# A change to a kernel

A Trainium2 kernel in raw Bass. Each change is traced through the code before it is run; then its result is given, and at the end why.

## The inputs

From the reference program:

~~~python
D_MODEL = 2048
BATCH = 1
SEQ = 256
DEPTH = 1
DEC_BATCH = 8
DEC_SEQ = 16
PAST_LEN = 512
CHUNK = 64
CONV_WIDTH = 4
RMS_EPS = 1e-6
SSM_INNER = D_MODEL
SSM_HEAD_DIM = 64
SSM_HEADS = SSM_INNER // SSM_HEAD_DIM
SSM_GROUPS = 4
SSM_HEADS_PER_GROUP = SSM_HEADS // SSM_GROUPS
SSM_STATE = 128
SSM_CONV_DIM = SSM_INNER + 2 * SSM_GROUPS * SSM_STATE
LRU_WIDTH = D_MODEL
LRU_BLOCKS = 16
LRU_BLOCK_WIDTH = LRU_WIDTH // LRU_BLOCKS
LRU_C = 8.0
N_EXPERT_GROUPS = 4
EXPERTS_PER_GROUP = 8
N_EXPERTS = N_EXPERT_GROUPS * EXPERTS_PER_GROUP
TOP_K = 2
EXPERT_FF = D_MODEL // 4
MOE_BLOCK = 256
PLE_DIM = 256
OFF_Z = SSM_INNER
OFF_XBC = OFF_Z + SSM_CONV_DIM
OFF_DT = OFF_XBC + SSM_HEADS
OFF_GY = OFF_DT + LRU_WIDTH
OFF_XL = OFF_GY + LRU_WIDTH
OFF_GM = OFF_XL + D_MODEL
IN_DIM = OFF_GM + D_MODEL
kernel_name = 'hybrid_ssd_rglru_hiermoe_stream_step'
~~~

The reference program's inputs, by name, type and shape:

~~~text
x_prompt: float32 [1, 256, 2048]
x_sample: float32 [8, 16, 2048]
state_ssm: float32 [1, 8, 32, 64, 128]
state_ssm_conv: float32 [1, 8, 3, 3072]
state_lru: float32 [1, 8, 2048]
state_lru_conv: float32 [1, 8, 3, 2048]
p_prompt: float32 [1, 1, 256, 256]
p_sample: float32 [1, 8, 16, 256]
g_mix: float32 [1, 2048]
w_in: float32 [1, 2048, 13344]
conv_m_w: float32 [1, 4, 3072]
conv_m_b: float32 [1, 3072]
dt_bias: float32 [1, 32]
a_log: float32 [1, 32]
d_skip: float32 [1, 32]
g_ssm: float32 [1, 2048]
w_out_m: float32 [1, 2048, 2048]
conv_r_w: float32 [1, 4, 2048]
conv_r_b: float32 [1, 2048]
w_lru_a: float32 [1, 16, 128, 128]
b_lru_a: float32 [1, 2048]
w_lru_x: float32 [1, 16, 128, 128]
b_lru_x: float32 [1, 2048]
lru_lambda: float32 [1, 2048]
w_out_r: float32 [1, 2048, 2048]
w_o: float32 [1, 2048, 2048]
g_ffn: float32 [1, 2048]
w_router_group: float32 [1, 2048, 4]
b_router_group: float32 [1, 4]
w_router_expert: float32 [1, 2048, 32]
b_router_expert: float32 [1, 32]
w_exp_gate: float32 [1, 32, 2048, 512]
w_exp_up: float32 [1, 32, 2048, 512]
w_exp_down: float32 [1, 32, 512, 2048]
g_ple: float32 [1, 2048]
w_ple_gate: float32 [1, 2048, 2048]
w_ple: float32 [1, 256, 2048]
g_final: float32 [2048]
~~~

## The kernel

This version passes the check below. Parts that the changes do not touch are left out, as marked.

~~~python
import concourse.bass as bass
from concourse import mybir
from contextlib import ExitStack
PARAM_DMAS, CONSTS = 13, 14
SSD_LINKS, LRU_LINKS = 50, 24
D = 2048
KC = D // 128
SEQ, NSEQ, SLEN = 256, 8, 16
T = SEQ + NSEQ * SLEN
NT = T // 128
HEADS, HP, NST, GROUPS = 32, 64, 128, 4
HPG = HEADS // GROUPS
XBC = D + 2 * GROUPS * NST
TAPS = 4
HIST = TAPS - 1
PADDED = HIST + SEQ + NSEQ * (HIST + SLEN)
CONV = PADDED - HIST
S0 = SEQ + HIST
SPAD = SLEN + HIST
OFF_Z, OFF_X = 0, D
OFF_B, OFF_C = OFF_X + D, OFF_X + D + GROUPS * NST
OFF_DT = OFF_X + XBC
OFF_GY = OFF_DT + HEADS
OFF_XL = OFF_GY + D
OFF_GM = OFF_XL + D
OFF_GR = OFF_GM + D
EG, EPG = 4, 8
NE = EG * EPG
FF = D // 4
FC = FF // 128
SLOTS = 64
PASSES = T // SLOTS
PAIRS = NE // 2
PLE = 256
EPS = 1e-6
SLAB = 256
SLABF = KC * SLAB
BIG = 1.0e30
P_GMIX, P_GFFN, P_GPLE, P_GSSM = 0, 16, 32, 48
P_BA, P_BX, P_LAM, P_CB = 64, 80, 96, 112
P_CW = 152
P_CR = P_CW + TAPS * 24
P_ROWS = P_CR + TAPS * 16
NCONV = 40
C_DT, C_CUM, C_DD, C_DDF = 0, 3, 6, 9
def hybrid_stream_step(nc, a, outs, scr):
    fp32, i32 = mybir.dt.float32, mybir.dt.int32
    ALU, ACT, AX = mybir.AluOpType, mybir.ActivationFunctionType, mybir.AxisListType
    ds = bass.ds
# ... lines 50 to 52 left out
    with ctx:
        arena = ctx.enter_context(nc.sbuf_tensor("arena", [128, 53200], fp32))
        banks = [ctx.enter_context(nc.psum_tensor(f"bank{i}", [128, 512], fp32)) for i in range(8)]
        def sem(name):
            return ctx.enter_context(nc.semaphore(name))
        class Region:
            def __init__(self, start, size):
                self.at, self.end = start, start + size
            def take(self, n, parts=128):
                self.at += n
                assert self.at <= self.end, (self.at, self.end)
                return arena[0:parts, self.at - n:self.at]
        def v3(ap, x):
            return ap.rearrange("p (x y) -> p x y", x=x)
        RING, RA, RY, RH, RT = 0, 6 * SLABF, 6 * SLABF + 6144, 6 * SLABF + 2 * 6144, 6 * SLABF + 3 * 6144
        slot = [arena[:, s * SLABF:(s + 1) * SLABF] for s in range(6)]
        slab = [v3(s, KC) for s in slot]
        xnT = v3(arena[:, RA:RA + 6144], KC)
        x_res = v3(arena[:, RA:RA + 6144], NT)
        Y = v3(arena[:, RY:RY + 6144], KC)
        H = v3(arena[:, RH:RH + 6144], KC)
        x_in = v3(arena[:, RH:RH + 6144], NT)
        hist_rows = arena[0:NSEQ * HIST, RY:RY + XBC + D]
        keep = Region(RT, 4040)
        ident = keep.take(128)
        ones = keep.take(128)
        before = keep.take(128)
        causal = v3(keep.take(256), 2)
        stream_of = keep.take(NSEQ)
        pcol = keep.take(384)
        convmem = v3(keep.take(NCONV * 27), NCONV)
        tokcol = v3(keep.take(10 * HEADS), 10)
        lru_h0 = v3(keep.take(128), NSEQ)
# ... lines 86 to 90 left out
        sm = keep.take(256)
# ... lines 92 to 109 left out
        BT, CT = rh.take(T), rh.take(T)
# ... lines 111 to 116 left out
        rl = Region(3 * SLABF, 3 * SLABF)
        xl, gy, lr, li, la_, lt = (v3(rl.take(4 * T), 4) for _ in range(6))
        lw = v3(slot[2][:, 0:1024], 8)
        rm = Region(3 * SLABF, SLABF)
        sg_m, sg_r, t_m, t_r = ([rm.take(T) for _ in range(2)] for _ in range(4))
        rd = Region(3 * SLABF, SLABF)
        dtT, dA, cumT, ddT, dtmp, dtmp2, rmask = (rd.take(T, 32) for _ in range(7))
        ddfT = rd.take(128, 32)
        dcol = rd.take(8, 32)
        w_dt = v3(slot[5][:, 512:512 + KC * HEADS], KC)
        nrm = [slot[4][:, 0:D], slot[4][:, D:2 * D]]
        prow = v3(slot[5][:, 0:384], 3)
        consts_ready = sem("consts_ready")
        params_in = sem("params_in")
        setup_in = sem("setup_in")
        x_loaded = [sem(f"x_loaded{t}") for t in range(NT)]
        ptr_done = sem("ptr_done")
        hist_T, hist_evac = sem("hist_T"), sem("hist_evac")
        n_sq, n_ms, n_rt, n_scaled = sem("n_sq"), sem("n_ms"), sem("n_rt"), sem("n_scaled")
        n_tr, n_evac = sem("n_tr"), sem("n_evac")
        dt_loaded, dt_done, dt_step, dt_act = sem("dt_loaded"), sem("dt_done"), sem("dt_step"), sem("dt_act")
        dt_tr, cum_stored = sem("dt_tr"), sem("cum_stored")
# ... lines 139 to 160 left out
        L = v3(rr.take(NT * 36), NT)
# ... lines 162 to 205 left out
        def staging(n):
            return xtok[n - NT] if NT <= n < 2 * NT else nrm[n % 2]
        def cols(w, at):
            return w[0, :, ds(at, SLAB)].rearrange("(k p) c -> p k c", p=128)
        class Chain:
            def __init__(self, eng, s):
                self.eng, self.s, self.base, self.k = eng, s, 0, 0
            def __call__(self, ins):
                self.k += 1
                ins.then_inc(self.s, 1)
                self.eng.wait_ge(self.s, self.base + self.k)
            def loop(self, i, per):
                self.start = self.base + self.k
                self.base, self.k = self.start + i * per, 0
            def end(self, trips, per):
                assert self.k == per, self.k
                self.base, self.k = self.start + trips * per, 0
        def ridx_col(k, t):
            return ridx[:, k * NT + t:k * NT + t + 1]
        def spread(ap, n):
            return ap.unsqueeze(len(ap.shape)).broadcast_to(list(ap.shape) + [n])
        def spread_mid(ap, n):
            return ap.unsqueeze(1).broadcast_to([ap.shape[0], n] + list(ap.shape[1:]))
        def streams(ap):
            return ap[:, SEQ:T].rearrange("p (b t) -> p b t", t=SLEN)
        def pstreams(ap):
            return ap[:, S0:PADDED].rearrange("p (b t) -> p b t", t=SPAD)
        lru_rows = slot[5][:, 1536:1664]
        tail_rows = arena[0:27, 4 * SLABF:4 * SLABF + NCONV * 128]
        ss_c, ms_c, rt_c, rstd_c = 128, 140, 152, 164
        lam_s = 176
        wait_stop = sem("wait_stop")
        block = ctx.enter_context(nc.Block())
        @block.sync
        def _(sp):
            for t in range(NT):
                src = a["x_prompt"][0, t * 128:(t + 1) * 128, :] if t < 2 else a["x_sample"].rearrange("b s d -> (b s) d")
                sp.dma_start(x_in[:, t, :], src).then_inc(x_loaded[t], 16)
            sp.dma_start(w_dt, w_in[0, :, OFF_DT:OFF_DT + HEADS].rearrange("(k p) c -> p k c", p=128)).then_inc(dt_loaded, 16)
            sp.wait_ge(params_in, 16 * PARAM_DMAS)
            def load_slab(parity, w, at, used, count):
                sp.wait_ge(used, count)
                sp.sem_inc(wait_stop, 1)
                sp.dma_start(slab[parity], cols(w, at)).then_inc(slab_loaded[parity], 16)
            with sp.Fori(0, GROUPS) as g:
                sp.wait_ge(proj_done, 10 * g + 1)
                for n, off in enumerate((OFF_B, OFF_C)):
                    sp.dma_start(slab[2][:, :, n * 128:(n + 1) * 128],
                                 w_in[0, :, ds(g * NST + off, NST)].rearrange("(k p) c -> p k c", p=128)).then_inc(side_loaded, 16)
                load_slab(0, w_in, g * 512 + OFF_X, proj_done, 10 * g + 1)
                load_slab(1, w_in, g * 512 + OFF_X + SLAB, proj_done, 10 * g + 2)
                sp.wait_ge(cum_stored, 16)
                sp.wait_ge(dt_tr, 1)
                sp.wait_ge(y_done, 4 * g + 1)
                sp.wait_ge(y_mm, 4 * g + 1)
                sp.dma_start(decay, acum_d[ds(g * HPG, HPG), :].partition_broadcast(128)).then_inc(cum_loaded, 16)
                for half in range(2):
                    sp.dma_start(growth[half * 64:(half + 1) * 64, :, :],
# ... lines 264 to 267 left out
            with sp.Fori(0, GROUPS) as g:
# ... lines 269 to 272 left out
                for n, name in enumerate(("w_lru_a", "w_lru_x")):
                    sp.dma_start(lw[:, 4 * n:4 * n + 4, :], a[name][0, ds(g * 4, 4), :, :].rearrange("n k j -> k n j")).then_inc(side_loaded, 16)
                load_slab(0, w_in, g * 512 + OFF_GY, proj_done, 8 * g + 44)
                load_slab(1, w_in, g * 512 + OFF_GY + SLAB, proj_done, 8 * g + 46)
# ... lines 277 to 288 left out
            def load_expert(e, n):
                for i, (dst, name) in enumerate(((w_gate, "w_exp_gate"), (w_up, "w_exp_up"), (w_down, "w_exp_down"))):
                    sp.wait_ge(e_step, n * 4 + (1, 2, 4)[i])
                    sp.dma_start(dst, a[name][0, ds(e, 1), :, :].rearrange("o (k p) c -> p (o k) c", p=128)).then_inc(ew_loaded[i], 16)
            sp.wait_ge(wo_mm, 27)
            sp.wait_ge(mix_done, KC + 2)
# ... lines 295 to 317 left out
        @block.gpsimd
        def _(pool):
            pool.memset(slot[5][:, 0:384], 0.0).then_inc(consts_ready, 1)
            pool.memset(ident, 0.0).then_inc(consts_ready, 1)
            pool.memset(ones, 1.0).then_inc(consts_ready, 1)
            pool.memset(convmem[:, :, 0:HIST], 0.0).then_inc(consts_ready, 1)
            pool.wait_ge(consts_ready, 4)
            pool.affine_select(out=ident, in_=ident, compare_op=ALU.not_equal, fill=1.0, base=0,
                               pattern=[[-1, 128]], channel_multiplier=1).then_inc(consts_ready, 1)
            pool.affine_select(out=before, in_=ones, compare_op=ALU.is_gt, fill=0.0, base=0,
                               pattern=[[1, 128]], channel_multiplier=-1).then_inc(consts_ready, 1)
            pool.affine_select(out=causal[:, 0, :], in_=ones, compare_op=ALU.is_ge, fill=0.0, base=0,
                               pattern=[[1, 128]], channel_multiplier=-1).then_inc(consts_ready, 1)
            pool.affine_select(out=stream_of, in_=ones[:, 0:NSEQ], compare_op=ALU.is_ge, fill=0.0, base=0,
                               pattern=[[-SLEN, NSEQ]], channel_multiplier=1).then_inc(consts_ready, 1)
            pool.wait_ge(consts_ready, 8)
            pool.affine_select(out=stream_of, in_=stream_of, compare_op=ALU.is_ge, fill=0.0, base=SLEN - 1,
                               pattern=[[SLEN, NSEQ]], channel_multiplier=-1).then_inc(consts_ready, 1)
            pool.affine_select(out=v3(causal[:, 1, :], NSEQ), in_=v3(causal[:, 0, :], NSEQ), compare_op=ALU.is_ge,
                               fill=0.0, base=0, pattern=[[-SLEN, NSEQ], [0, SLEN]], channel_multiplier=1).then_inc(consts_ready, 1)
            pool.memset(rmask, 1.0).then_inc(consts_ready, 1)
            pool.wait_ge(consts_ready, 11)
            pool.memset(rmask[:, 0:SEQ].rearrange("p (c t) -> p c t", t=128)[:, :, 0:1], 0.0).then_inc(consts_ready, 1)
            pool.memset(rmask[:, SEQ:T].rearrange("p (c t) -> p c t", t=SLEN)[:, :, 0:1], 0.0).then_inc(consts_ready, 1)
            pool.iota(iota64, pattern=[[1, 64]], base=0, channel_multiplier=0, allow_small_or_imprecise_dtypes=True).then_inc(consts_ready, 1)
            assert CONSTS == 14
            pool.dma_start(hist_rows[:, 0:XBC], a["state_ssm_conv"][0].rearrange("b k c -> (b k) c")).then_inc(setup_in, 16)
            pool.dma_start(hist_rows[:, XBC:XBC + D], a["state_lru_conv"][0].rearrange("b k c -> (b k) c")).then_inc(setup_in, 16)
            pool.dma_start(sm[:, 0:128], a["state_lru"][0].rearrange("b (c p) -> (b c) p", p=128)).then_inc(setup_in, 16)
            pool.dma_start(dcol[:, 0:1], a["dt_bias"].rearrange("o h -> h o")).then_inc(setup_in, 16)
            pool.dma_start(dcol[:, 1:2], a["a_log"].rearrange("o h -> h o")).then_inc(setup_in, 16)
            for half in range(2):
                pool.dma_start(dskip[half * 64:(half + 1) * 64, :],
                               a["d_skip"][0].rearrange("(c h) -> h c", h=2)[half].partition_broadcast(64),
                               allow_slow_non_contiguous=True).then_inc(setup_in, 16)
            pool.wait_ge(dt_step, 3)
            pool.dma_start(acum_d, cumT).then_inc(cum_stored, 16)
            def load_h0(jj, parity):
                pool.dma_start(h0[parity], a["state_ssm"][0].rearrange("b (c h) p n -> (h p) c b n", h=2)[:, ds(jj, 1)].rearrange("q o b n -> q (o b) n")
                               ).then_inc(h0_loaded[parity], 16)
            pool.wait_ge(dt_tr, 1)
            for j in range(2):
                load_h0(j, j)
            def store_h(jj, parity):
                pool.wait_ge(hn_done, jj + 2)
                pool.dma_start(ssm_s[0].rearrange("b (c h) p n -> (h p) c b n", h=2)[:, ds(jj, 1)].rearrange("q o b n -> q (o b) n"),
                               h0[parity]).then_inc(hn_stored, 16)
                pool.wait_ge(hn_stored, jj * 16 + 16)
# ... lines 366 to 383 left out
            pool.iota(ie32, pattern=[[1, NE]], base=0, channel_multiplier=0, allow_small_or_imprecise_dtypes=True).then_inc(consts_ready, 1)
            pool.iota(ir32, pattern=[[-1, NE]], base=100, channel_multiplier=0, allow_small_or_imprecise_dtypes=True).then_inc(consts_ready, 1)
            pool.wait_ge(pass_ready, 1)
            n_pass = pool.value_load(npass_i[0:1, 0:1], min_val=1, max_val=PASSES)
# ... lines 388 to 398 left out
        def _(act):
            A = nc.scalar.activation
# ... lines 401 to 406 left out
            n = 0
            def rows(src, at, count):
                done = 0
                while done < count:
                    r = at + done
                    m = min(count - done, 128 - r % 128)
                    act.dma_start(prow[r % 128:r % 128 + m, r // 128, :], src[done:done + m, :]).then_inc(params_in, 16)
                    done += m
                    nonlocal n
                    n += 1
            r16 = lambda ap: ap.rearrange("o (c p) -> (o c) p", p=128)
            act.wait_ge(consts_ready, 1)
            for name, at in (("g_mix", P_GMIX), ("g_ffn", P_GFFN), ("g_ple", P_GPLE), ("g_ssm", P_GSSM),
                             ("b_lru_a", P_BA), ("b_lru_x", P_BX), ("lru_lambda", P_LAM)):
                rows(r16(a[name]), at, 16)
            rows(r16(a["conv_m_b"]), P_CB, 24)
            rows(r16(a["conv_r_b"]), P_CB + 24, 16)
            rows(a["conv_m_w"].rearrange("o k (c p) -> (o k c) p", p=128), P_CW, 96)
            rows(a["conv_r_w"].rearrange("o k (c p) -> (o k c) p", p=128), P_CR, 64)
            assert n == PARAM_DMAS, n
            def square_tile(n, src):
                if n in (NT - 1, 3 * NT - 1):
                    act.wait_ge(n_tr, 4 * (n - 1))
                A(staging(n), src, ACT.Square, accum_out=sm[:, ss_c + n:ss_c + n + 1]).then_inc(n_sq, 1)
                act.wait_ge(n_ms, n + 1)
                A(sm[:, rt_c + n:rt_c + n + 1], sm[:, ms_c + n:ms_c + n + 1], ACT.Sqrt).then_inc(n_rt, 1)
            for t in range(NT):
                act.wait_ge(x_loaded[t], 16)
                square_tile(t, x_in[:, t, :])
            act.wait_ge(consts_ready, CONSTS)
            act.wait_ge(setup_in, 16 * 7)
            act.wait_ge(dt_step, 1)
            A(dA, dtmp2, ACT.Exp).then_inc(dt_act, 1)
            A(dcol[:, 2:3], dcol[:, 1:2], ACT.Exp).then_inc(dt_act, 1)
            act.wait_ge(dt_step, 2)
            A(ddT, cumT, ACT.Ln).then_inc(dt_act, 1)
            act.wait_ge(dt_step, 4)
            A(ddT, ddT, ACT.Exp).then_inc(dt_act, 1)
            A(dcol[:, 4:5], cumT[:, SEQ - 1:SEQ], ACT.Exp).then_inc(dt_act, 1)
            for b in range(2):
                act.wait_ge(hist_T, b + 1)
                A(convmem[:, 20 * b:20 * b + 20, HIST:27], v3(banks[6 + b][:, 0:480], 20), ACT.Copy).then_inc(hist_evac, 1)
            act.wait_ge(hist_T, 3)
            A(lru_h0, v3(banks[3][:, 0:128], NSEQ), ACT.Copy).then_inc(hist_evac, 1)
            act.wait_ge(dt_step, 6)
            A(sm[:, lam_s + 16:lam_s + 32], sm[:, lam_s:lam_s + 16], ACT.Exp).then_inc(dt_act, 1)
            act.wait_ge(dt_step, 7)
            A(sm[:, lam_s + 48:lam_s + 64], sm[:, lam_s + 32:lam_s + 48], ACT.Ln).then_inc(dt_act, 1)
            def to_padded(n, nconv, m):
                act.wait_ge(proj_done, n + 3)
                act.wait_ge(conv_done, nconv + 1)
                bank, r = banks[m % 2], raw[m % 2]
                A(r[:, HIST:S0], bank[:, 0:SEQ], ACT.Copy)
                A(pstreams(r)[:, :, HIST:SPAD], streams(bank[:, 0:T]), ACT.Copy).then_inc(proj_free, 1)
            with act.Fori(0, GROUPS) as g:
                conv_out = [BT, CT] + [xsT[:, j, :] for j in range(4)]
                def silu(m):
                    act.wait_ge(conv_done, 6 * g + m + 3)
                    c = acc[m % 2]
                    A(conv_out[m][:, 0:SEQ], c[:, 0:SEQ], ACT.Silu)
                    A(streams(conv_out[m]), pstreams(c)[:, :, 0:SLEN], ACT.Silu).then_inc(silu_done, 1)
# ... lines 468 to 480 left out
                act.wait_ge(hT0_done, g + 1)
                A(hT0, banks[7][:, :], ACT.Copy).then_inc(hT0_evac, 1)
                act.wait_ge(pst_done, g + 1)
                act.wait_ge(pst_stored, 16 * g + 1)
# ... lines 485 to 546 left out
            with act.Fori(0, n_pass) as p:
                act.wait_ge(comb_done, p * (2 * NT) + 2 * NT + 1)
                with act.Fori(0, PAIRS) as q:
                    for x in range(2):
                        E = p * NE + 2 * q + x
# ... lines 552 to 580 left out
            act.wait_ge(tails_stored, 96)
            act.wait_ge(pst_stored, 16 * GROUPS + 1)
            act.wait_ge(hn_stored, 16 * KC)
        @block.vector
        def _(dve):
            V = nc.vector
            link = Chain(dve, dch)
            TT, TS, STT = V.tensor_tensor, V.tensor_scalar, V.scalar_tensor_tensor
# ... lines 589 to 598 left out
            def norm_tile(n, src, gain, dst, t):
                dve.wait_ge(n_sq, n + 1)
                TS(sm[:, ms_c + n:ms_c + n + 1], sm[:, ss_c + n:ss_c + n + 1], 1.0 / D, EPS, ALU.mult, ALU.add).then_inc(n_ms, 1)
                dve.wait_ge(n_rt, n + 1)
                rstd = sm[:, rstd_c + n:rstd_c + n + 1]
                link(V.reciprocal(rstd, sm[:, rt_c + n:rt_c + n + 1]))
                TS(staging(n), src, rstd, None, ALU.mult).then_inc(n_scaled, 1)
                for b in range(4):
                    dve.wait_ge(n_tr, 4 * n + b + 1)
                    TT(dst[:, 4 * b:4 * b + 4, t * 128:(t + 1) * 128], v3(banks[b][:, :], 4),
                       spread(pcol[:, gain + 4 * b:gain + 4 * b + 4], 128), ALU.mult).then_inc(n_evac, 1)
            dve.wait_ge(ptr_done, 1)
            link(V.tensor_copy(pcol, banks[6][:, 0:384]))
            for t in range(NT):
                norm_tile(t, x_in[:, t, :], P_GMIX, xnT, t)
            dve.wait_ge(dt_done, 1)
            dve.wait_ge(setup_in, 16 * 7)
            dve.wait_ge(consts_ready, CONSTS)
            link(TS(dtmp, banks[4][0:HEADS, 0:T], dcol[:, 0:1], None, ALU.add))
            STT(dtmp2, dtmp, -1.0, dtmp, ALU.mult, ALU.min).then_inc(dt_step, 1)
            dve.wait_ge(dt_act, 2)
            TS(cumT, dA, 1.0, None, ALU.add).then_inc(dt_step, 1)
            dve.wait_ge(dt_act, 3)
            link(TS(cumT, cumT, 1.0, 1e-30, ALU.subtract, ALU.max))
            link(V.reciprocal(cumT, cumT))
# ... lines 624 to 636 left out
            link(TT(ddT, ddT, dtT, ALU.mult))
            TS(ddfT, ddT[:, 0:128], dcol[:, 4:5], None, ALU.mult).then_inc(dt_step, 1)
            lam = pcol[:, P_LAM:P_LAM + 16]
            l0, l1, l2, l3 = (sm[:, lam_s + 16 * i:lam_s + 16 * i + 16] for i in range(4))
            STT(l0, lam, -1.0, lam, ALU.mult, ALU.min).then_inc(dt_step, 1)
            dve.wait_ge(dt_act, 6)
            TS(l2, l1, 1.0, None, ALU.add).then_inc(dt_step, 1)
            dve.wait_ge(dt_act, 7)
            link(TS(l2, l2, 1.0, 1e-30, ALU.subtract, ALU.max))
            link(V.reciprocal(l2, l2))
            link(TT(l1, l1, l2, ALU.mult))
            link(TT(l3, l3, l1, ALU.mult))
            link(TS(l0, lam, -1.0, 0.0, ALU.mult, ALU.max))
            link(TT(l0, l0, l3, ALU.add))
            link(TS(lam_c, l0, -8.0, None, ALU.mult))
            dve.wait_ge(dt_tr, 1)
            link(V.tensor_copy(tokcol, v3(banks[5][:, 0:320], 10)))
            def conv(nproj, nconv, m, c, tap, out):
                r, o = raw[m % 2], acc[m % 2]
                V.tensor_copy(r[:, 0:HIST], convmem[:, c, 0:HIST])
                link(V.tensor_copy(pstreams(r)[:, :, 0:HIST], convmem[:, c, HIST:27].rearrange("p (b t) -> p b t", t=HIST)))
                dve.wait_ge(proj_free, nproj + 3)
                if out is None:
                    dve.wait_ge(silu_done, nconv + 1)
                op = TS(o[:, 0:CONV], r[:, 0:CONV], tap(0), pcol[:, ds(c + P_CB, 1)], ALU.mult, ALU.add)
                V.tensor_copy(convmem[:, c, 0:HIST], r[:, SEQ:S0])
                V.tensor_copy(convmem[:, c, HIST:27].rearrange("p (b t) -> p b t", t=HIST), pstreams(r)[:, :, SLEN:SPAD])
                link(op)
                for k in range(1, TAPS - 1):
                    link(STT(o[:, 0:CONV], r[:, k:k + CONV], tap(k), o[:, 0:CONV], ALU.mult, ALU.add))
                k = TAPS - 1
                if out is None:
                    STT(o[:, 0:CONV], r[:, k:k + CONV], tap(k), o[:, 0:CONV], ALU.mult, ALU.add).then_inc(conv_done, 1)
                else:
                    STT(out[:, 0:SEQ], r[:, k:k + SEQ], tap(k), o[:, 0:SEQ], ALU.mult, ALU.add)
                    STT(streams(out), pstreams(r)[:, :, HIST:SPAD], tap(k), pstreams(o)[:, :, 0:SLEN], ALU.mult, ALU.add).then_inc(conv_done, 1)
            with dve.Fori(0, GROUPS) as g:
                link.loop(g, SSD_LINKS)
                dve.wait_ge(cum_loaded, 48 * g + 48)
                for t in range(NT):
                    d = decay[:, :, t * 128:(t + 1) * 128]
                    op = TT(d, d, spread(tokcol[:, C_CUM + t, ds(g * HPG, HPG)], 128), ALU.subtract)
                    op = link(op)
                TS(decay, decay, 0.0, None, ALU.min).then_inc(seg_ready, 1)
                for m in range(6):
                    c = (g + 16, g + 20, 4 * g, 4 * g + 1, 4 * g + 2, 4 * g + 3)[m]
                    conv(10 * g + m, 6 * g + m, m, c, lambda k: pcol[:, ds(c + (P_CW + 24 * k), 1)], None)
                dve.wait_ge(aux_done, 5 * g + 1)
                TT(cbm[:, 0:2, :], v3(banks[2][:, 0:256], 2), spread_mid(causal[:, 0, :], 2), ALU.mult)
                link(TT(cbm[:, 2, :], banks[2][:, 256:384], causal[:, 1, :], ALU.mult))
                dve.wait_ge(aux_done, 5 * g + 2)
                link(V.tensor_copy(Btok, v3(banks[3][:, 0:384], 3)))
                link(TT(Bseg, spread_mid(Btok[:, 2, :], NSEQ), spread(stream_of, NST), ALU.mult))
# ... lines 690 to 712 left out
                    dve.wait_ge(st_mm, 4 * g + j + 1)
                    link(TT(hb, hb, spread(dec, NST), ALU.mult))
                    TT(hb[:, 0:4, :], hb[:, 0:4, :], v3(banks[6][:, :], 4), ALU.add)
                    TT(hb[:, 4:8, :], hb[:, 4:8, :], v3(banks[7][:, :], 4), ALU.add).then_inc(hn_done, 1)
                    dve.wait_ge(y_act, 4 * g + j + 1)
                    link(TT(ss_acc, ss_acc, ysq[j % 2], ALU.add))
                link.end(GROUPS, SSD_LINKS)
            dve.wait_ge(hn_stored, 16 * KC)
            dve.wait_ge(pst_stored, 16 * GROUPS + 1)
            with dve.Fori(0, GROUPS) as g:
                link.loop(g, LRU_LINKS)
                for m in range(4):
                    c = 4 * g + m + 24
# ... lines 726 to 747 left out
                dve.wait_ge(proj_free, 8 * g + 8 + 40 + 2)
                TT(H[:, ds(4 * g, 4), :], la_, gy, ALU.mult).then_inc(l_done, 1)
                link.end(GROUPS, LRU_LINKS)
            dve.wait_ge(rs_mm, 1)
# ... lines 752 to 779 left out
            R = lambda c: rcol[:, c, :]
# ... lines 781 to 797 left out
            def first_of(oh, vals, top, cand):
                link(TT(oh, vals, spread(top, NE), ALU.is_equal))
                link(TT(oh, oh, spread_mid(ir32, NT), ALU.mult))
                link(V.tensor_reduce(cand, oh, AX.X, ALU.max))
                link(TT(oh, oh, spread(cand, NE), ALU.is_equal))
# ... lines 803 to 833 left out
            with dve.Fori(0, n_pass) as p:
# ... lines 835 to 844 left out
                def next_pick(q):
                    for t in range(NT):
                        last = TT(pick[:, t, :].rearrange("p (e s) -> p e s", s=SLOTS),
                                  spread(rankm[:, t, ds(q * 2, 2)] if not isinstance(q, int) else rankm[:, t, 2 * q:2 * q + 2], SLOTS),
                                  spread_mid(iota64, 2), ALU.is_equal)
                    last.then_inc(pick_ready, 1)
                def next_tokens(n):
                    for b in range(4):
                        dve.wait_ge(xe_tr, n * 4 + b + 2)
                        TT(xe[:, 4 * b:4 * b + 4, :], v3(banks[4 + b % 2][:, :], 4),
                           spread(pcol[:, P_GFFN + 4 * b:P_GFFN + 4 * b + 4], 128), ALU.mult).then_inc(xe_evac, 1)
                next_pick(0)
                next_tokens(p * (PAIRS + 1))
                with dve.Fori(0, PAIRS) as q:
                    next_pick((q + 1) % PAIRS)
                    for x in range(2):
                        E = p * NE + 2 * q + x
# ... lines 862 to 886 left out
            for t in range(NT):
                dve.wait_ge(f_sq, t + 1)
                TS(sm[:, 4 + t:5 + t], sm[:, t:t + 1], 1.0 / D, EPS, ALU.mult, ALU.add).then_inc(f_ms, 1)
                dve.wait_ge(f_rt, t + 1)
                V.reciprocal(sm[:, 12 + t:13 + t], sm[:, 8 + t:9 + t]).then_inc(f_rc, 1)
                dve.wait_ge(f_rc, t + 1)
                STT(yfin[t], x_res[:, t, :], sm[:, 12 + t:13 + t], gfin, ALU.mult, ALU.mult).then_inc(f_ok, 1)
        @block.tensor
        def _(pe):
# ... lines 896 to 898 left out
                pe.sem_inc(started, 1)
            pe.sem_inc(mix_mm, 2)
            pe.sem_inc(wo_mm, 3)
            pe.sem_inc(ple_mm, 3)
            pe.sem_inc(e_step, 4)
            pe.wait_ge(consts_ready, CONSTS)
            pe.wait_ge(params_in, 16 * PARAM_DMAS)
            for b in range(3):
                last = tr(banks[6][:, 128 * b:128 * b + 128], prow[:, b, :], ident)
            last.then_inc(ptr_done, 1)
            def norm_T(n):
                pe.wait_ge(n_scaled, n + 1)
                for b in range(4):
                    pe.wait_ge(n_evac, 4 * n + b + 1)
                    for q in range(4):
                        last = tr(banks[b][:, 128 * q:128 * q + 128], staging(n)[:, (4 * b + q) * 128:(4 * b + q + 1) * 128], ident)
                    last.then_inc(n_tr, 1)
            for t in range(NT):
                norm_T(t)
            pe.wait_ge(n_evac, 12 + 4)
            pe.wait_ge(dt_loaded, 16)
            for k in range(KC):
                last = mm(banks[4][0:HEADS, 0:T], w_dt[:, k, :], xnT[:, k, :], start=(k == 0), stop=(k == KC - 1))
            last.then_inc(dt_done, 1)
            pe.wait_ge(setup_in, 16 * 7)
            for b in range(2):
                for c in range(20):
                    last = tr(banks[6 + b][:, 24 * c:24 * c + 24], hist_rows[:, (20 * b + c) * 128:(20 * b + c + 1) * 128], ident[0:24, 0:24])
                last.then_inc(hist_T, 1)
            tr(banks[3][:, 0:128], sm[:, 0:128], ident).then_inc(hist_T, 1)
            def dt_columns():
                pe.wait_ge(dt_step, 5)
                for n, (src, t) in enumerate([(dtT, 0), (dtT, 1), (dtT, 2), (cumT, 0), (cumT, 1), (cumT, 2),
                                              (ddT, 0), (ddT, 1), (ddT, 2), (ddfT, 0)]):
                    last = tr(banks[5][:, 32 * n:32 * n + 32], src[:, t * 128:(t + 1) * 128], ident[0:32, 0:32])
                last.then_inc(dt_tr, 1)
            dt_columns()
            pe.wait_ge(hist_evac, 3)
            with pe.Fori(0, GROUPS) as g:
                def group_slab(m, w):
                    for c in range(2):
                        pe.wait_ge(proj_free, 10 * g + m + c + 1)
                        for k in range(KC):
                            last = mm(banks[(m + c) % 2][:, 0:T], w[:, k, c * 128:(c + 1) * 128], xnT[:, k, :],
                                      start=(k == 0), stop=(k == KC - 1))
                        last.then_inc(proj_done, 1)
                pe.wait_ge(side_loaded, 32 * g + 32)
                group_slab(0, slab[2])
                pe.wait_ge(slab_loaded[0], 32 * g + 16)
                group_slab(2, slab[0])
                pe.wait_ge(slab_loaded[1], 32 * g + 16)
                group_slab(4, slab[1])
                pe.wait_ge(slab_loaded[0], 32 * g + 32)
                group_slab(6, slab[0])
                pe.wait_ge(silu_done, 6 * g + 6 + 2)
# ... lines 954 to 956 left out
                    last = mm(banks[2][:, t * 128:(t + 1) * 128], BT[:, t * 128:(t + 1) * 128], CT[:, t * 128:(t + 1) * 128],
                              start=True, stop=True)
                last.then_inc(aux_done, 1)
                for t in range(NT):
                    last = tr(banks[3][:, t * 128:(t + 1) * 128], BT[:, t * 128:(t + 1) * 128], ident)
                last.then_inc(aux_done, 1)
                for t in range(NT):
                    for j in range(4):
                        last = tr(banks[4 + t][:, j * 128:(j + 1) * 128], xsT[:, j, t * 128:(t + 1) * 128], ident)
                    last.then_inc(aux_done, 1)
                pe.wait_ge(slab_loaded[1], 32 * g + 32)
                group_slab(8, slab[1])
                pe.wait_ge(aux_evac, 3 * g + 3)
                mm(banks[7][:, :], Btok[:, 0, :], x_dd[:, 0, :], start=True, stop=True).then_inc(hT0_done, 1)
                for j in range(4):
                    mm(banks[3][:, j * 128:(j + 1) * 128], x_ddf[:, j * 128:(j + 1) * 128], Btok[:, 0, :], start=True, stop=False)
# ... lines 973 to 993 left out
                    last.then_inc(y_mm, 1)
                    pe.wait_ge(hn_done, 4 * g + j + 1)
                    for half in range(2):
                        last = mm(banks[6 + half][:, :], x_dd[:, 2, j * 128:(j + 1) * 128], Bseg[:, 4 * half:4 * half + 4, :],
                                  start=True, stop=True)
                    last.then_inc(st_mm, 1)
            with pe.Fori(0, GROUPS) as g:
                for s in range(4):
                    pe.wait_ge(slab_loaded[s % 2], 32 * g + (s // 2) * 16 + 128 + 16)
                    for c in range(2):
                        m = 2 * s + c
                        pe.wait_ge(proj_free, 8 * g + m + 41)
                        for k in range(KC):
# ... lines 1007 to 1013 left out
                for m in range(4):
                    pe.wait_ge(l_sig, 4 * g + m + 1)
                    b = 2 + 2 * (m % 2)
                    mm(banks[b][:, 0:T], lw[:, m, :], xl[:, m, :], start=True, stop=True)
                    mm(banks[b + 1][:, 0:T], lw[:, 4 + m, :], xl[:, m, :], start=True, stop=True).then_inc(l_mm, 1)
            mm(banks[6][:, 0:T], ones, ss_acc, start=True, stop=True).then_inc(rs_mm, 1)
            pe.wait_ge(proj_free, 72 + 2)
            with pe.Fori(0, 8) as i:
                for s, rhs in enumerate((xnT, Y, xnT, H)):
# ... lines 1023 to 1025 left out
                    if s == 3:
                        pe.wait_ge(l_done, GROUPS + 1)
                        pe.wait_ge(rs_ms, 1)
                    pe.wait_ge(slab_loaded[s % 2], 32 * i + (s // 2) * 16 + 256 + 16)
# ... lines 1030 to 1080 left out
            with pe.Fori(0, n_pass) as p:
                def pick_tokens(n):
                    pe.wait_ge(pick_ready, n + 1)
                    for b in range(4):
                        pe.wait_ge(xe_evac, n * 4 + b + 1)
                        for q4 in range(4):
                            for t in range(NT):
                                last = mm(banks[4 + b % 2][:, q4 * 128:(q4 + 1) * 128], xtok[t][:, (4 * b + q4) * 128:(4 * b + q4 + 1) * 128],
                                          pick[:, t, :], start=(t == 0), stop=(t == NT - 1))
                        last.then_inc(xe_tr, 1)
                pick_tokens(p * (PAIRS + 1))
                with pe.Fori(0, PAIRS) as q:
                    for x in range(2):
                        E = p * NE + 2 * q + x
# ... lines 1095 to 1136 left out
_INS = ['x_prompt', 'x_sample', 'state_ssm', 'state_ssm_conv', 'state_lru', 'state_lru_conv', 'p_prompt', 'p_sample',
# ... lines 1138 to 1141 left out
_OUTS = [(1, SEQ, D), (NSEQ, SLEN, D),
         (1, 1, HEADS, HP, NST), (1, 1, HIST, XBC), (1, 1, D), (1, 1, HIST, D),
         (1, NSEQ, HEADS, HP, NST), (1, NSEQ, HIST, XBC), (1, NSEQ, D), (1, NSEQ, HIST, D)]
def kernel(**inputs):
# ... lines 1146 to 1152 left out
    for name in _INS:
        x = _np.ascontiguousarray(inputs[name])
        arrays[f"in_{name}_dram"] = x
        ins[name] = nc.dram_tensor(f"in_{name}_dram", x.shape, _mybir.dt.from_np(x.dtype), kind="ExternalInput").ap()
    outs = [nc.dram_tensor(f"out_{i}_dram", s, f32, kind="ExternalOutput").ap() for i, s in enumerate(_OUTS)]
    scratch = [nc.dram_tensor(n, s, f32).ap() for n, s in
# ... lines 1159 to 1163 left out
~~~

## The check

Each version is built for the chip and then run in the instruction-level simulator with its race detector on. The run must end, and the outputs must be finite and agree with the reference within bounds. A version can fail by a data race, a semaphore race, a deadlock, NaN or inf, wrong values, a read of memory that it has not written, or a refusal by the build. The simulator fills memory that was never written with NaN and refuses most reads of bytes that still belong to an earlier tile.

## Change 1, to the kernel above

~~~diff
--- before.py
+++ after.py
@@ -1,7 +1,7 @@
 import concourse.bass as bass
 from concourse import mybir
 from contextlib import ExitStack
-PARAM_DMAS, CONSTS = 13, 14
+PARAM_DMAS, CONSTS = 12, 14
 SSD_LINKS, LRU_LINKS = 50, 24
 D = 2048
 KC = D // 128
@@ -120,6 +120,7 @@
         rm = Region(3 * SLABF, SLABF)
         sg_m, sg_r, t_m, t_r = ([rm.take(T) for _ in range(2)] for _ in range(4))
         rd = Region(3 * SLABF, SLABF)
+        dt4, sel = slot[5][:, 1024:1024 + T], slot[5][:, 1024 + T:1024 + T + HEADS]
         dtT, dA, cumT, ddT, dtmp, dtmp2, rmask = (rd.take(T, 32) for _ in range(7))
         ddfT = rd.take(128, 32)
         dcol = rd.take(8, 32)
@@ -128,7 +129,8 @@
         prow = v3(slot[5][:, 0:384], 3)
         consts_ready = sem("consts_ready")
         params_in = sem("params_in")
-        setup_in = sem("setup_in")
+        setup_in, hist_in, gmix_in = sem("setup_in"), sem("hist_in"), sem("gmix_in")
+        dt_part, dt_sel, tok_ready = sem("dt_part"), sem("dt_sel"), sem("tok_ready")
         x_loaded = [sem(f"x_loaded{t}") for t in range(NT)]
         ptr_done = sem("ptr_done")
         hist_T, hist_evac = sem("hist_T"), sem("hist_evac")
@@ -238,11 +240,12 @@
         block = ctx.enter_context(nc.Block())
         @block.sync
         def _(sp):
+            sp.wait_ge(consts_ready, 1)
+            sp.dma_start(prow[0:16, 0, :], a["g_mix"].rearrange("o (c p) -> (o c) p", p=128)).then_inc(gmix_in, 16)
             for t in range(NT):
                 src = a["x_prompt"][0, t * 128:(t + 1) * 128, :] if t < 2 else a["x_sample"].rearrange("b s d -> (b s) d")
                 sp.dma_start(x_in[:, t, :], src).then_inc(x_loaded[t], 16)
             sp.dma_start(w_dt, w_in[0, :, OFF_DT:OFF_DT + HEADS].rearrange("(k p) c -> p k c", p=128)).then_inc(dt_loaded, 16)
-            sp.wait_ge(params_in, 16 * PARAM_DMAS)
             def load_slab(parity, w, at, used, count):
                 sp.wait_ge(used, count)
                 sp.sem_inc(wait_stop, 1)
@@ -321,6 +324,9 @@
             pool.memset(ident, 0.0).then_inc(consts_ready, 1)
             pool.memset(ones, 1.0).then_inc(consts_ready, 1)
             pool.memset(convmem[:, :, 0:HIST], 0.0).then_inc(consts_ready, 1)
+            pool.dma_start(hist_rows[:, 0:XBC], a["state_ssm_conv"][0].rearrange("b k c -> (b k) c")).then_inc(hist_in, 16)
+            pool.dma_start(hist_rows[:, XBC:XBC + D], a["state_lru_conv"][0].rearrange("b k c -> (b k) c")).then_inc(hist_in, 16)
+            pool.dma_start(sm[:, 0:128], a["state_lru"][0].rearrange("b (c p) -> (b c) p", p=128)).then_inc(hist_in, 16)
             pool.wait_ge(consts_ready, 4)
             pool.affine_select(out=ident, in_=ident, compare_op=ALU.not_equal, fill=1.0, base=0,
                                pattern=[[-1, 128]], channel_multiplier=1).then_inc(consts_ready, 1)
@@ -341,9 +347,6 @@
             pool.memset(rmask[:, SEQ:T].rearrange("p (c t) -> p c t", t=SLEN)[:, :, 0:1], 0.0).then_inc(consts_ready, 1)
             pool.iota(iota64, pattern=[[1, 64]], base=0, channel_multiplier=0, allow_small_or_imprecise_dtypes=True).then_inc(consts_ready, 1)
             assert CONSTS == 14
-            pool.dma_start(hist_rows[:, 0:XBC], a["state_ssm_conv"][0].rearrange("b k c -> (b k) c")).then_inc(setup_in, 16)
-            pool.dma_start(hist_rows[:, XBC:XBC + D], a["state_lru_conv"][0].rearrange("b k c -> (b k) c")).then_inc(setup_in, 16)
-            pool.dma_start(sm[:, 0:128], a["state_lru"][0].rearrange("b (c p) -> (b c) p", p=128)).then_inc(setup_in, 16)
             pool.dma_start(dcol[:, 0:1], a["dt_bias"].rearrange("o h -> h o")).then_inc(setup_in, 16)
             pool.dma_start(dcol[:, 1:2], a["a_log"].rearrange("o h -> h o")).then_inc(setup_in, 16)
             for half in range(2):
@@ -415,8 +418,18 @@
                     nonlocal n
                     n += 1
             r16 = lambda ap: ap.rearrange("o (c p) -> (o c) p", p=128)
-            act.wait_ge(consts_ready, 1)
-            for name, at in (("g_mix", P_GMIX), ("g_ffn", P_GFFN), ("g_ple", P_GPLE), ("g_ssm", P_GSSM),
+            act.wait_ge(consts_ready, 3)
+            A(sm[:, 250:251], ones[:, 0:1], ACT.Sqrt)
+            def square_tile(n, src):
+                if n in (NT - 1, 3 * NT - 1):
+                    act.wait_ge(n_tr, 4 * (n - 1))
+                A(staging(n), src, ACT.Square, accum_out=sm[:, ss_c + n:ss_c + n + 1]).then_inc(n_sq, 1)
+                act.wait_ge(n_ms, n + 1)
+                A(sm[:, rt_c + n:rt_c + n + 1], sm[:, ms_c + n:ms_c + n + 1], ACT.Sqrt).then_inc(n_rt, 1)
+            for t in range(NT):
+                act.wait_ge(x_loaded[t], 16)
+                square_tile(t, x_in[:, t, :])
+            for name, at in (("g_ffn", P_GFFN), ("g_ple", P_GPLE), ("g_ssm", P_GSSM),
                              ("b_lru_a", P_BA), ("b_lru_x", P_BX), ("lru_lambda", P_LAM)):
                 rows(r16(a[name]), at, 16)
             rows(r16(a["conv_m_b"]), P_CB, 24)
@@ -424,17 +437,13 @@
             rows(a["conv_m_w"].rearrange("o k (c p) -> (o k c) p", p=128), P_CW, 96)
             rows(a["conv_r_w"].rearrange("o k (c p) -> (o k c) p", p=128), P_CR, 64)
             assert n == PARAM_DMAS, n
-            def square_tile(n, src):
-                if n in (NT - 1, 3 * NT - 1):
-                    act.wait_ge(n_tr, 4 * (n - 1))
-                A(staging(n), src, ACT.Square, accum_out=sm[:, ss_c + n:ss_c + n + 1]).then_inc(n_sq, 1)
-                act.wait_ge(n_ms, n + 1)
-                A(sm[:, rt_c + n:rt_c + n + 1], sm[:, ms_c + n:ms_c + n + 1], ACT.Sqrt).then_inc(n_rt, 1)
-            for t in range(NT):
-                act.wait_ge(x_loaded[t], 16)
-                square_tile(t, x_in[:, t, :])
             act.wait_ge(consts_ready, CONSTS)
-            act.wait_ge(setup_in, 16 * 7)
+            for b in range(2):
+                act.wait_ge(hist_T, b + 1)
+                A(convmem[:, 20 * b:20 * b + 20, HIST:27], v3(banks[6 + b][:, 0:480], 20), ACT.Copy).then_inc(hist_evac, 1)
+            act.wait_ge(hist_T, 3)
+            A(lru_h0, v3(banks[3][:, 0:128], NSEQ), ACT.Copy).then_inc(hist_evac, 1)
+            act.wait_ge(setup_in, 16 * 4)
             act.wait_ge(dt_step, 1)
             A(dA, dtmp2, ACT.Exp).then_inc(dt_act, 1)
             A(dcol[:, 2:3], dcol[:, 1:2], ACT.Exp).then_inc(dt_act, 1)
@@ -443,11 +452,6 @@
             act.wait_ge(dt_step, 4)
             A(ddT, ddT, ACT.Exp).then_inc(dt_act, 1)
             A(dcol[:, 4:5], cumT[:, SEQ - 1:SEQ], ACT.Exp).then_inc(dt_act, 1)
-            for b in range(2):
-                act.wait_ge(hist_T, b + 1)
-                A(convmem[:, 20 * b:20 * b + 20, HIST:27], v3(banks[6 + b][:, 0:480], 20), ACT.Copy).then_inc(hist_evac, 1)
-            act.wait_ge(hist_T, 3)
-            A(lru_h0, v3(banks[3][:, 0:128], NSEQ), ACT.Copy).then_inc(hist_evac, 1)
             act.wait_ge(dt_step, 6)
             A(sm[:, lam_s + 16:lam_s + 32], sm[:, lam_s:lam_s + 16], ACT.Exp).then_inc(dt_act, 1)
             act.wait_ge(dt_step, 7)
@@ -608,13 +612,20 @@
                     TT(dst[:, 4 * b:4 * b + 4, t * 128:(t + 1) * 128], v3(banks[b][:, :], 4),
                        spread(pcol[:, gain + 4 * b:gain + 4 * b + 4], 128), ALU.mult).then_inc(n_evac, 1)
             dve.wait_ge(ptr_done, 1)
-            link(V.tensor_copy(pcol, banks[6][:, 0:384]))
+            link(V.tensor_copy(pcol[:, 0:16], banks[6][:, 0:16]))
             for t in range(NT):
                 norm_tile(t, x_in[:, t, :], P_GMIX, xnT, t)
+            dve.wait_ge(consts_ready, CONSTS)
+            link(TT(sel, ident[:, 0:32], ident[:, 32:64], ALU.add))
+            link(TT(sel, sel, ident[:, 64:96], ALU.add))
+            TT(sel, sel, ident[:, 96:128], ALU.add).then_inc(dt_sel, 1)
+            dve.wait_ge(dt_part, 1)
+            V.tensor_copy(dt4, banks[4][:, 0:T]).then_inc(dt_sel, 1)
+            dve.wait_ge(ptr_done, 2)
+            link(V.tensor_copy(pcol, banks[3][:, 128:512]))
             dve.wait_ge(dt_done, 1)
-            dve.wait_ge(setup_in, 16 * 7)
-            dve.wait_ge(consts_ready, CONSTS)
-            link(TS(dtmp, banks[4][0:HEADS, 0:T], dcol[:, 0:1], None, ALU.add))
+            dve.wait_ge(setup_in, 16 * 4)
+            link(TS(dtmp, banks[5][0:HEADS, 0:T], dcol[:, 0:1], None, ALU.add))
             STT(dtmp2, dtmp, -1.0, dtmp, ALU.mult, ALU.min).then_inc(dt_step, 1)
             dve.wait_ge(dt_act, 2)
             TS(cumT, dA, 1.0, None, ALU.add).then_inc(dt_step, 1)
@@ -649,8 +660,6 @@
             link(TS(l0, lam, -1.0, 0.0, ALU.mult, ALU.max))
             link(TT(l0, l0, l3, ALU.add))
             link(TS(lam_c, l0, -8.0, None, ALU.mult))
-            dve.wait_ge(dt_tr, 1)
-            link(V.tensor_copy(tokcol, v3(banks[5][:, 0:320], 10)))
             def conv(nproj, nconv, m, c, tap, out):
                 r, o = raw[m % 2], acc[m % 2]
                 V.tensor_copy(r[:, 0:HIST], convmem[:, c, 0:HIST])
@@ -670,17 +679,22 @@
                 else:
                     STT(out[:, 0:SEQ], r[:, k:k + SEQ], tap(k), o[:, 0:SEQ], ALU.mult, ALU.add)
                     STT(streams(out), pstreams(r)[:, :, HIST:SPAD], tap(k), pstreams(o)[:, :, 0:SLEN], ALU.mult, ALU.add).then_inc(conv_done, 1)
-            with dve.Fori(0, GROUPS) as g:
-                link.loop(g, SSD_LINKS)
+            ssd_at = link.base + link.k
+            def ssd_group(g):
+                link.base, link.k = ssd_at + g * SSD_LINKS, 0
+                for m in range(6):
+                    c = (g + 16, g + 20, 4 * g, 4 * g + 1, 4 * g + 2, 4 * g + 3)[m]
+                    conv(10 * g + m, 6 * g + m, m, c, lambda k: pcol[:, ds(c + (P_CW + 24 * k), 1)], None)
+                if isinstance(g, int):
+                    dve.wait_ge(dt_tr, 1)
+                    V.tensor_copy(tokcol, v3(banks[5][:, 0:320], 10)).then_inc(tok_ready, 1)
+                    dve.wait_ge(tok_ready, 1)
                 dve.wait_ge(cum_loaded, 48 * g + 48)
                 for t in range(NT):
                     d = decay[:, :, t * 128:(t + 1) * 128]
                     op = TT(d, d, spread(tokcol[:, C_CUM + t, ds(g * HPG, HPG)], 128), ALU.subtract)
                     op = link(op)
                 TS(decay, decay, 0.0, None, ALU.min).then_inc(seg_ready, 1)
-                for m in range(6):
-                    c = (g + 16, g + 20, 4 * g, 4 * g + 1, 4 * g + 2, 4 * g + 3)[m]
-                    conv(10 * g + m, 6 * g + m, m, c, lambda k: pcol[:, ds(c + (P_CW + 24 * k), 1)], None)
                 dve.wait_ge(aux_done, 5 * g + 1)
                 TT(cbm[:, 0:2, :], v3(banks[2][:, 0:256], 2), spread_mid(causal[:, 0, :], 2), ALU.mult)
                 link(TT(cbm[:, 2, :], banks[2][:, 256:384], causal[:, 1, :], ALU.mult))
@@ -716,7 +730,11 @@
                     TT(hb[:, 4:8, :], hb[:, 4:8, :], v3(banks[7][:, :], 4), ALU.add).then_inc(hn_done, 1)
                     dve.wait_ge(y_act, 4 * g + j + 1)
                     link(TT(ss_acc, ss_acc, ysq[j % 2], ALU.add))
-                link.end(GROUPS, SSD_LINKS)
+                assert link.k == SSD_LINKS, link.k
+            ssd_group(0)
+            with dve.Fori(1, GROUPS) as g:
+                ssd_group(g)
+            link.base, link.k = ssd_at + GROUPS * SSD_LINKS, 0
             dve.wait_ge(hn_stored, 16 * KC)
             dve.wait_ge(pst_stored, 16 * GROUPS + 1)
             with dve.Fori(0, GROUPS) as g:
@@ -902,10 +920,8 @@
             pe.sem_inc(ple_mm, 3)
             pe.sem_inc(e_step, 4)
             pe.wait_ge(consts_ready, CONSTS)
-            pe.wait_ge(params_in, 16 * PARAM_DMAS)
-            for b in range(3):
-                last = tr(banks[6][:, 128 * b:128 * b + 128], prow[:, b, :], ident)
-            last.then_inc(ptr_done, 1)
+            pe.wait_ge(gmix_in, 16)
+            tr(banks[6][:, 0:16], prow[0:16, 0, :], ident[0:16, 0:16]).then_inc(ptr_done, 1)
             def norm_T(n):
                 pe.wait_ge(n_scaled, n + 1)
                 for b in range(4):
@@ -915,26 +931,32 @@
                     last.then_inc(n_tr, 1)
             for t in range(NT):
                 norm_T(t)
-            pe.wait_ge(n_evac, 12 + 4)
-            pe.wait_ge(dt_loaded, 16)
-            for k in range(KC):
-                last = mm(banks[4][0:HEADS, 0:T], w_dt[:, k, :], xnT[:, k, :], start=(k == 0), stop=(k == KC - 1))
-            last.then_inc(dt_done, 1)
-            pe.wait_ge(setup_in, 16 * 7)
+            pe.wait_ge(hist_in, 16 * 3)
             for b in range(2):
                 for c in range(20):
                     last = tr(banks[6 + b][:, 24 * c:24 * c + 24], hist_rows[:, (20 * b + c) * 128:(20 * b + c + 1) * 128], ident[0:24, 0:24])
                 last.then_inc(hist_T, 1)
+            pe.wait_ge(n_evac, 12 + 4)
             tr(banks[3][:, 0:128], sm[:, 0:128], ident).then_inc(hist_T, 1)
+            pe.wait_ge(dt_loaded, 16)
+            for k in range(KC // 4):
+                for j in range(4):
+                    last = mm(banks[4][32 * j:32 * j + HEADS, 0:T], w_dt[:, 4 * k + j, :], xnT[:, 4 * k + j, :],
+                              start=(k == 0), stop=(k == KC // 4 - 1))
+            last.then_inc(dt_part, 1)
+            pe.wait_ge(params_in, 16 * PARAM_DMAS)
+            for b in range(3):
+                last = tr(banks[3][:, 128 + 128 * b:256 + 128 * b], prow[:, b, :], ident)
+            last.then_inc(ptr_done, 1)
+            pe.wait_ge(dt_sel, 2)
+            mm(banks[5][0:HEADS, 0:T], sel, dt4, start=True, stop=True).then_inc(dt_done, 1)
             def dt_columns():
                 pe.wait_ge(dt_step, 5)
                 for n, (src, t) in enumerate([(dtT, 0), (dtT, 1), (dtT, 2), (cumT, 0), (cumT, 1), (cumT, 2),
                                               (ddT, 0), (ddT, 1), (ddT, 2), (ddfT, 0)]):
                     last = tr(banks[5][:, 32 * n:32 * n + 32], src[:, t * 128:(t + 1) * 128], ident[0:32, 0:32])
                 last.then_inc(dt_tr, 1)
-            dt_columns()
-            pe.wait_ge(hist_evac, 3)
-            with pe.Fori(0, GROUPS) as g:
+            def ssd_group(g):
                 def group_slab(m, w):
                     for c in range(2):
                         pe.wait_ge(proj_free, 10 * g + m + c + 1)
@@ -944,6 +966,9 @@
                         last.then_inc(proj_done, 1)
                 pe.wait_ge(side_loaded, 32 * g + 32)
                 group_slab(0, slab[2])
+                if isinstance(g, int):
+                    pe.wait_ge(hist_evac, 3)
+                    dt_columns()
                 pe.wait_ge(slab_loaded[0], 32 * g + 16)
                 group_slab(2, slab[0])
                 pe.wait_ge(slab_loaded[1], 32 * g + 16)
@@ -997,6 +1022,9 @@
                         last = mm(banks[6 + half][:, :], x_dd[:, 2, j * 128:(j + 1) * 128], Bseg[:, 4 * half:4 * half + 4, :],
                                   start=True, stop=True)
                     last.then_inc(st_mm, 1)
+            ssd_group(0)
+            with pe.Fori(1, GROUPS) as g:
+                ssd_group(g)
             with pe.Fori(0, GROUPS) as g:
                 for s in range(4):
                     pe.wait_ge(slab_loaded[s % 2], 32 * g + (s // 2) * 16 + 128 + 16)
~~~

### Trace

1. Hunks in order.
   - `PARAM_DMAS` goes from 13 to 12.
   - `dt4` and `sel` are new views of slot 5.
   - New semaphores: `hist_in`, `gmix_in`, `dt_part`, `dt_sel`, `tok_ready`.
   - SP loads g_mix itself, and its `params_in` wait goes.
   - Pool issues the history loads earlier, on `hist_in`; `setup_in` now counts 4.
   - ACT does a dummy Sqrt into `sm[:, 250:251]`, runs the squares before the parameter DMAs, and copies history before the dt work.
   - DVE copies 16 columns of `pcol`, then builds `sel`, copies `dt4` from bank 4, copies all of `pcol` from bank 3, and reads dt from bank 5.
   - The DVE group body is peeled: convs first, then `tokcol` from bank 5 (group 0 only), then the decay work.
   - PE: g_mix transpose in bank 6, history in banks 6, 7 and 3, dt in four column tiles of bank 4, parameters in bank 3, sum in bank 5; `dt_columns` moves after `group_slab(0, slab[2])`.

2. Parameter count. Seven 16-row vectors give 7 DMAs. `conv_m_b` at 112 with 24 rows crosses 128, giving 2. `conv_r_b` at 136 gives 1. `conv_m_w` covers 152 to 247, giving 1. `conv_r_w` covers 248 to 311 and crosses 256, giving 2. The sum is 13; without g_mix it is 12, so the assert holds.

3. Slot 5 layout. `prow` is 0:384, `w_dt` is 512:1024, `dt4` is 1024:1408, `sel` is 1408:1440, `lru_rows` is 1536:1664. No overlap among these. `prow` is zeroed by Pool's first memset; SP waits for `consts_ready` 1 and ACT for 3. The g_mix transpose reads rows 0 to 15 while ACT's DMAs fill rows 16 and up, which is disjoint. Whether anything else uses `sm` column 250 is partly left out: kernel; the printed `sm` uses end at column 239.

4. Bank 6. PE writes `banks[6][:, 0:16]`, and DVE copies it under `link`. Is the history write to bank 6 ordered after that copy? PE first passes `norm_T(0)`, whose `pe.wait_ge(n_scaled, n + 1)` needs a DVE instruction behind the linked copy. The order holds. The history loads into `hist_rows` lie in RY, apart from `x_in` in RH and `xnT` in RA.

5. The dt sum. For j = 0..3 the outputs start at partitions 0, 32, 64, 96 with M = 32. Each is its own quadrant, and the Trainium skill's PSUM page says groups in different quadrants of one bank are independent, so four open groups with their own `start` do not clear one another. Chunks 4k+j for k = 0..3 cover all 16. `sel[p, h]` is 1 where p mod 32 = h, so `sel` transposed times `dt4` adds the four partial sums. `dt_sel` reaches 2 only after both operands are written, and DVE's `dt_part` wait covers the bank 4 read. Values agree.

6. Bank 3. After `n_evac` 16 PE transposes `sm[:, 0:128]` into `banks[3][:, 0:128]`, raising `hist_T` to 3. ACT then reads it: `A(lru_h0, v3(banks[3][:, 0:128], NSEQ), ACT.Copy)`. PE goes on to `tr(banks[3][:, 128 + 128 * b:256 + 128 * b], ...)`. Does PE wait for ACT's copy? Between them stand `dt_loaded` and `params_in` only. The 12 parameter DMAs are issued by ACT before its history copies, so `params_in` does not imply them. The `hist_evac` 3 wait comes only inside `ssd_group(0)`. DVE's read of `banks[3][:, 128:512]` after `ptr_done` 2 is likewise unordered with ACT's read. Bytes are disjoint, but bank and quadrants are shared, and the skill's PSUM page counts any two engines on one bank and quadrant at once as a collision. In time, 16 matmuls of 384 columns and the parameter wait separate them, so a real overlap is unlikely though nothing forbids it.

7. History into `convmem`. Conv m=0 on DVE reads `convmem[:, c, HIST:27]`. ACT's history copies now precede its `dt_act` increments, and DVE waits `dt_act` 7 before any conv. ACT is strict FIFO, so this closes.

8. Progress of group 0.
   - PE runs `group_slab(0)` with credited `proj_free`, then waits `hist_evac` 3 and `dt_step` 5. Neither depends on later PE work, and DVE reaches `dt_step` 5 and 7 without a conv.
   - SP loads `slab[2]` and slabs 0 and 1, then waits `cum_stored` and `dt_tr`; `dt_columns` supplies `dt_tr` before PE needs further slabs.
   - DVE's convs need ACT's `proj_free`. Where ACT waits for `seg_ready` relative to its `to_padded` calls is partly left out: kernel. No printed line forms a cycle.
   - SP's dropped `params_in` wait: early slab loads touch slots 0 to 2, and the `decay` load follows `dt_tr`, hence PE's own `params_in` wait.

9. The moved convs. DVE used to wait `cum_loaded` before any conv; now group 0's convs run before `tokcol` and before that wait, so `raw` and `acc` are written before `dt_columns` has certainly read `dtT`, `cumT`, `ddT` in slot 3. The places of `raw` and `acc` are partly left out: kernel. No finding here.

10. Bank 5, the moved `tokcol` copy.
    - Writer: `dt_columns` puts ten 32-column transposes into `banks[5][:, 0:320]`.
    - Reader: after six convs, `dve.wait_ge(dt_tr, 1)` then `V.tensor_copy(tokcol, v3(banks[5][:, 0:320], 10)).then_inc(tok_ready, 1)`.
    - Next writer of bank 5: in the same group, `tr(banks[4 + t][:, j * 128:(j + 1) * 128], xsT[...], ident)` with t = 1, columns 0:512.

    Which wait holds that write behind the copy? PE waits `silu_done` 6·0 + 8. The two extra counts are credit, so this needs the sixth silu, which needs conv m = 5's `conv_done`.

    Before the change the `tokcol` copy stood ahead of all convs, under `link`, so conv, silu and PE followed it. Now conv m = 5 raises `conv_done` first and the copy comes afterwards on DVE.

    The only wait on `tok_ready` is DVE's own, `dve.wait_ge(tok_ready, 1)`. The `aux_done` waits run the other way, and `aux_evac` is awaited by PE only after all three x transposes.

11. Does timing or an unseen line close step 10? The PE path passes the silu, the bank 2 matmuls, the bank 3 transposes and four transposes into bank 4, so the copy usually ends first, but that is duration and no order. Three lines right after the `silu_done` wait are left out; the diff does not alter them, and a wait there would have to depend on a DVE step after the copy, such as `seg_ready`, to help. In the later groups no `tokcol` copy exists, so the hazard is confined to group 0.

12. Link accounting. `tokcol` left the `link` chain and uses `tok_ready`, so `SSD_LINKS` stays 50; `ssd_at` is taken after all preceding links, group g starts at `ssd_at + 50g`, and after the loop the base is `ssd_at + 200`. These agree.

13. Weighing. Beside DVE's bank 3 read of step 6, two accesses lack an order: the bank 5 read into `tokcol` against PE's x transposes over the same bytes, and ACT's bank 3 read against PE's parameter transposes in the same bank. The first is the stronger, because the same columns are read and overwritten with no semaphore path on the printed lines; the bank 3 pair is met earlier. Both are the same kind. The chance of a pass rests on the left-out PE lines or on the detector needing an actual overlap. The forecast is a data race.

Verdict before the run: it fails with a data race (chance of passing: 24 in 100).

### Result

The version failed with a data race.

~~~text
PsumBankConflict: PSUM bank conflict (core 0): PE WRITE(bank3) and the earlier Activation READ(bank3) both use PSUM bank 3, partitions 0-31, and nothing orders them: the earlier instruction is Activation instruction #22 and engine PE is only synchronized with Activation instructions through #7.
Prior Instruction I-569 : ACT Activation wait:S[hist_T]>=3 out=[dt.float32@arena_set+45440:[[53200, 128], [1, 128]]] in=[dt.float32@bank3_set:[[512, 128], [1, 128]], 0, 1, 0] func=ActivationFunctionType.Copy  update:S[hist_evac]++1
Current Instruction I-3473 :  PE Matmult wait:S[params_in]>=192 out=[dt.float32@bank3_set+128:[[512, 128], [1, 128]]] in=[dt.float32@arena_set+43008:[[53200, 128], [1, 128]], dt.float32@arena_set+20480:[[53200, 128], [1, 128]]] start_tensor_calc=True stop_tensor_calc=True is_transpose=True tile_size=(128, 128) tile_position=(0, 0) 
~~~

## Trying a fix

Step 6 found it: Activation's I-569 reads `lru_h0` from bank 3 and PE's I-3473 writes `bank3_set+128`, behind `params_in` 192 only. PE needs `hist_evac` 3 before that write. Step 10's bank 5 pair needs `tok_ready` 1 before the x transposes.

~~~diff
--- before.py
+++ after.py
@@ -946,4 +946,5 @@
             last.then_inc(dt_part, 1)
             pe.wait_ge(params_in, 16 * PARAM_DMAS)
+            pe.wait_ge(hist_evac, 3)
             for b in range(3):
                 last = tr(banks[3][:, 128 + 128 * b:256 + 128 * b], prow[:, b, :], ident)
@@ -986,4 +987,5 @@
                     last = tr(banks[3][:, t * 128:(t + 1) * 128], BT[:, t * 128:(t + 1) * 128], ident)
                 last.then_inc(aux_done, 1)
+                pe.wait_ge(tok_ready, 1)
                 for t in range(NT):
                     for j in range(4):
~~~

Both waits name the increment attached to the earlier read. ACT's history copies need `hist_T` 3, which PE raises beforehand, and the `tokcol` copy needs six convs and `dt_tr`, all fed by earlier PE work, so neither wait closes a cycle. `tok_ready` stays at 1, which also satisfies the later groups. The remaining risk is a second fault in left-out layout, such as `raw` or `acc` sharing bytes with the dt rows. A pass is more likely than not. Chance of passing: 73 in 100.

The patched version passed the check.

The pass confirms the order on bank 3: the `hist_evac` wait stands before PE's write, a cure in kind, though the patched version was not run on a chip. PE gives up overlapping the parameter transposes with ACT's history copies, and the later `hist_evac` wait becomes redundant. Bank 2, emptied behind `n_evac` 16, is another place for the transposes. The `tok_ready` wait was not tested alone, so its need is unproven.

## Why change 1 failed

The Trainium skill's PSUM page forbids two engines on one bank and quadrant at once, disjoint columns included. Before the change the parameter transposes used bank 6 ahead of the history, and a `hist_evac` wait stood before the group loop. For bank 5, the linked `tokcol` copy stood ahead of every conv. On a chip, the page says, an overlap raises `PSUM_COLLISION` and colliding reads mostly return wrong data, so `lru_h0` could be spoiled.

The trace in hindsight. Step 6 decided it and holds: it names the lines, the missing wait and the shared bank. Recounted: 13 - 1 = 12 DMAs, the printed `sm` uses other than column 250 end at 239, bank 5 is 4 + 1.

Step 6's "a real overlap is unlikely" is a guess about time. Step 13 calls the bank 5 pair "the stronger" but places bank 3 earlier, and the message stops at bank 3.

The runs do not settle the bank 5 doubt of step 10. The first run ended before it, and the patched version carries `pe.wait_ge(tok_ready, 1)`, so it cannot show whether the left-out PE lines already gave that order. On the printed lines the wait is called for. Steps 3, 8 and 9 also rest on left-out lines. The pass shows no fault there.

To carry over. When a reordering puts a PE write into a PSUM bank and quadrant that another engine reads, find the waits, direct or through other engines, that order the two, even for disjoint columns; a semaphore raised by DMAs which the reader's engine issued earlier does not cover the read.
